# A change to a kernel

A Trainium2 kernel in raw Bass. Each change is traced through the code before it is run; then its result is given, and at the end why.

## The inputs

From the reference program:

~~~python
D_MODEL = 1024
BATCH = 1
SEQ = 512
DEPTH = 1
S5_WIDTH = D_MODEL // 2
S5_GROUP = 16
S5_GROUPS = S5_WIDTH // S5_GROUP
S5_STATE = 64
HGRN_WIDTH = D_MODEL // 2
HGRN_HEAD_DIM = 128
HGRN_HEADS = HGRN_WIDTH // HGRN_HEAD_DIM
HGRN_CHUNK = 64
PEER_HEADS = 8
PEER_TOPK = 16
PEER_NKEYS = 128
PEER_NEXPERTS = PEER_NKEYS * PEER_NKEYS
PEER_QDIM = 256
PEER_TOKEN_BLOCK = 128
IN_COLS = S5_WIDTH + 4 * HGRN_WIDTH + 2 * D_MODEL
DEEPNORM_ALPHA = (2.0 * DEPTH) ** 0.25
DEEPNORM_BETA = (8.0 * DEPTH) ** -0.25
LN_EPS = 1e-5
RMS_EPS = 1e-6
kernel_name = "hybrid_s5_hgrn2_peer_deepnorm"
~~~

The reference program's inputs, by name, type and shape:

~~~text
x: float32 [1, 512, 1024]
w_in: float32 [1, 1024, 4608]
s5_lam_re: float32 [1, 32, 64]
s5_lam_im: float32 [1, 32, 64]
s5_b_re: float32 [1, 32, 64, 16]
s5_b_im: float32 [1, 32, 64, 16]
s5_c_re: float32 [1, 32, 16, 64]
s5_c_im: float32 [1, 32, 16, 64]
s5_d: float32 [1, 32, 16]
s5_log_step: float32 [1, 32]
s5_w_glu: float32 [1, 512, 512]
s5_b_glu: float32 [1, 512]
hgrn_lb_logits: float32 [2, 512]
hgrn_gnorm_w: float32 [1, 512]
w_pa: float32 [1, 512, 1024]
w_pb: float32 [1, 512, 1024]
w_o: float32 [1, 1024, 1024]
ln1_g: float32 [1, 1024]
ln1_b: float32 [1, 1024]
peer_w_q: float32 [1, 1024, 2048]
peer_sub_keys: float32 [1, 8, 2, 128, 128]
peer_u: float32 [1, 16384, 1024]
peer_v: float32 [1, 16384, 1024]
ln2_g: float32 [1, 1024]
ln2_b: float32 [1, 1024]
~~~

## The kernel

This version passes the check below. Parts that the changes do not touch are left out, as marked.

~~~python
from contextlib import ExitStack
import numpy as np
import concourse.bass as bass
from concourse import mybir
ALU = mybir.AluOpType
ACT = mybir.ActivationFunctionType
F32 = mybir.dt.float32
U32 = mybir.dt.uint32
U8 = mybir.dt.uint8
AX_X = mybir.AxisListType.X
P = 128
T = 512
D = 1024
NT = T // P
KD = D // P
W2 = 512
CH = W2 // P
G, NS, GH, L = 32, 64, 16, 8
NC = T // L
SCAN = 6
LEVELS = 7
# ... lines 22 to 27 stand in the diff
RMS_EPS = 1e-6
LOW = -3.0e38
ROUND = 1.5 * 2.0 ** 23
TWO_PI_A, TWO_PI_B, TWO_PI_C = 6.28125, 1.93500518798828125e-3, 3.0199159819e-7
PI = 3.1415925
CHUNK = 256
RING = 4
U_S5, U_F, U_Q, U_V, U_G, U_GA, U_GB, U_END = 0, 4, 8, 12, 16, 20, 28, 36
COL = {"u": 0, "q": 512, "f": 1024, "v": 1536, "g": 2048, "ga": 2560, "gb": 3584}
CHUNK_COLS = [COL[n] + CHUNK * i for n, m in
              (("u", 2), ("f", 2), ("q", 2), ("v", 2), ("g", 2), ("ga", 4), ("gb", 4)) for i in range(m)]
def hybrid_layer(nc, x, xT, w_in, lam_re, lam_im, b_re, b_im, c_re, c_im, d_skip, log_step, w_glu, b_glu,
                 lb_logits, gnorm, w_pa, w_pb, w_o, ln1_g, ln1_b, w_pq, keysT, peer_u, peer_v, ln2_g, ln2_b,
                 square_consts, sign_consts, iota16, level_masks, out):
    with ExitStack() as ctx:
        def sb(name, shape, dt=F32):
            return ctx.enter_context(nc.sbuf_tensor(name, shape, dt))
        def sem(name):
            return ctx.enter_context(nc.semaphore(name))
        arena = sb("arena", [P, 200 * 256])
        def part(kb, shape):
            n = int(np.prod(shape))
            v = arena[:, int(kb * 256):int(kb * 256) + n]
            if len(shape) == 1:
                return v
            names = "abcd"[:len(shape)]
            return v.rearrange(f"p ({' '.join(names)}) -> p {' '.join(names)}", **dict(zip(names, shape)))
        ring = part(0, [RING, KD, CHUNK])
        qT, fT, vS, gT = (part(32 + 8 * i, [CH, T]) for i in range(4))
        xTs = part(128, [KD, T])
        sga = part(144, [KD, T])
        sgb = part(160, [KD, T])
        WinT = part(64, [G, P])
        Toe = part(80, [G, P])
        Wout = part(96, [G, L + 1, GH])
        Uc = part(114, [G, NC])
        wtmp = part(122, [8, L + 1, GH])
        Ksb = part(144, [G, P])
# ... lines 66 to 71 stand in the diff
        scan2 = part(72, [G, NC])
        Yc = part(64, [G, NC])
        wglu = part(72, [CH, W2])
# ... lines 75 to 81 stand in the diff
        K0T = part(112, [CH, NT, P])
        sc = part(120, [CH, T])
        oT = fT
        wpa = part(64, [CH, D])
        wpb = part(80, [CH, D])
        wo = part(96, [KD, D])
        mT = part(176, [KD, T])
        x1 = part(128, [NT, D])
        yac = part(144, [NT, D])
        g1, b1 = part(160, [D]), part(164, [D])
        xin = [part(168, [D]), part(172, [D])]
# ... lines 93 to 125 left out
        ident, JT, mean = sq[:, 0, :], sq[:, 1, :], sq[:, 2, :]
        sgn2 = sb("sgn2", [P, 2])
        sgn, nsgn = sgn2[:, 0:1], sgn2[:, 1:2]
        iot = sb("iot", [P, K])
        masks = sb("masks", [P, LEVELS + 1, P], U8)
        eps = sb("eps", [P, 2])
        dsk = sb("dsk", [P, CH])
        bgl = sb("bgl", [P, CH])
        gnw = sb("gnw", [P, CH])
        lbl = sb("lbl", [P, 2, CH])
        lbs = sb("lbs", [P, 4, CH])
        lb, olb = lbs[:, 0, :], lbs[:, 1, :]
        cp = sb("cp", [P, 2, SCAN, G])
        state = part(96, [CH, P])
        stats = sb("stats", [P, 2, 6])
        mv = sb("mv", [P, 2])
        rstd = sb("rstd", [P, 2])
# ... lines 143 to 157 stand in the diff
        s_js = sem("s_js"); s_t1 = sem("s_t1"); s_su = sem("s_su")
        s_y = sem("s_y"); s_yc = sem("s_yc"); s_yT = sem("s_yT"); s_yd = sem("s_yd"); s_yg = sem("s_yg")
        s_glu = sem("s_glu"); s_wg = sem("s_wg"); s_z = sem("s_z"); s_ya = sem("s_ya")
        s_lbe = sem("s_lbe"); s_f = sem("s_f"); s_lf = sem("s_lf"); s_b = sem("s_b");
        s_df = sem("s_df"); s_de = sem("s_de"); s_qk = sem("s_qk"); s_sp = sem("s_sp"); s_sc = sem("s_sc")
# ... lines 163 to 169 stand in the diff
        m_x1c = sem("m_x1c"); m_xp = sem("m_xp"); m_xe = sem("m_xe"); m_q = sem("m_q"); m_qe = sem("m_qe")
        m_qt = sem("m_qt"); m_qte = sem("m_qte"); m_s = sem("m_s"); m_tk = sem("m_tk")
        m_tv = sem("m_tv"); m_ex = sem("m_ex"); m_idx = sem("m_idx")
        m_gU = [sem(f"m_gU{i}") for i in range(NBUF)]
        m_gV = [sem(f"m_gV{i}") for i in range(NBUF)]
        m_dot = sem("m_dot"); m_ge = sem("m_ge"); m_co = sem("m_co"); m_dg = sem("m_dg")
        m_v = sem("m_v"); m_ya = sem("m_ya")
        s_ln2 = sem("s_ln2"); s_l2v = sem("s_l2v"); s_l2s = sem("s_l2s"); s_res = sem("s_res"); s_out = sem("s_out")
        N_PAR = 4 + 8 + 2 + 4
        N_CST = 4
        block = ctx.enter_context(nc.Block())
        def kp(w):
# ... lines 182 to 217 stand in the diff
                sp.dma_start(wq[:, k], w_pq[k * P:(k + 1) * P, :]).then_inc(s_wq, 16)
            sp.wait_ge(s_o, CH * NT)
            sp.wait_ge(s_k0e, CH)
# ... lines 221 to 227 stand in the diff
            sp.wait_ge(s_m, KD)
            sp.dma_start(g1, ln1_g.partition_broadcast(P)).then_inc(s_ln, 16)
            sp.dma_start(b1, ln1_b.partition_broadcast(P)).then_inc(s_ln, 16)
            for i in range(NT):
                if i >= 2:
                    sp.wait_ge(s_x1r, 2 * (i - 1))
                sp.dma_start(xin[i % 2], x[i * P:(i + 1) * P, :]).then_inc(s_xi[i % 2], 16)
            sp.wait_ge(m_dot, K * BLOCKS)
            sp.dma_start(g2, ln2_g.partition_broadcast(P)).then_inc(s_ln2, 16)
            sp.dma_start(b2, ln2_b.partition_broadcast(P)).then_inc(s_ln2, 16)
            for i in range(NT):
                sp.wait_ge(s_res, i + 1)
                sp.dma_start(out[i * P:(i + 1) * P, :], yac[:, i]).then_inc(s_out, 16)
            sp.wait_ge(s_out, 16 * NT)
        @block.gpsimd
        def _(pool):
            pool.memset(eps[:, 0:1], LN_EPS).then_inc(s_cst, 8)
            pool.memset(eps[:, 1:2], RMS_EPS).then_inc(s_cst, 8)
# ... lines 246 to 256 stand in the diff
                n = GH * (L - tau)
                pool.dma_start(Toe[GH * tau:GH * tau + GH, :, GH * tau:P], Ksb[0:GH, :, 0:n]).then_inc(s_toe, 16)
            for lv in range(SCAN):
                w = 1 << lv
                for j in range(4):
                    gs = slice(8 * j, 8 * j + 8)
# ... lines 263 to 265 left out
                    else:
                        pool.wait_ge(s_su, 4 * (lv - 1) + j + 1)
                    pool.tensor_tensor(scan1[:, gs, w:], S[:, gs, 0:NC - w],
# ... lines 269 to 279 stand in the diff
            def gather_u(n, par, k):
                if k == 0:
                    until(m_idx, n + 1)
# ... lines 283 to 302 left out
            pool.wait_ge(s_mix, 2 * NT)
# ... lines 304 to 310 left out
        def _(act):
            count = [0]
            def chain(ins):
# ... lines 314 to 319 stand in the diff
            act.activation(lbs[:, 2:4, :], lbs[:, 2:4, :], ACT.Exp).then_inc(s_lbe, 1)
            act.wait_ge(s_ath, 1)
            act.activation(sm(6), sm(4), ACT.Exp).then_inc(s_trig, 1)
            act.wait_ge(s_ath, 2)
            act.activation(sm(7), sm(5), ACT.Sin, scale=0.5).then_inc(s_trig, 1)
            act.activation(sm(8), sm(5), ACT.Sin).then_inc(s_trig, 1)
            def unit(m):
                act.wait_ge(s_proj, m + 1)
                bank = PS[:, m % 2]
                if m < U_F:
                    act.activation(uT[:, m], bank.rearrange("p (c t) -> p t c", t=L), ACT.Copy).then_inc(s_pev, 1)
                elif m < U_Q:
                    act.activation(fT[:, m - U_F], bank, ACT.Sigmoid).then_inc(s_pev, 1)
                elif m < U_V:
                    act.activation(qT[:, m - U_Q], bank, ACT.Silu).then_inc(s_pev, 1)
                elif m < U_G:
                    c, th = (m - U_V) // 2, (m - U_V) % 2
                    act.activation(vS[:, 2 * th:2 * th + 2, CHUNK * c:CHUNK * c + CHUNK],
                                   bank.rearrange("p (a c) -> p a c", a=2), ACT.Copy).then_inc(s_pev, 1)
                elif m < U_GA:
                    act.activation(gT[:, m - U_G], bank, ACT.Silu).then_inc(s_pev, 1)
                elif m < U_GB:
                    if m == U_GA:
                        act.wait_ge(s_toe, 16 * L)
                    act.activation(sga[:, m - U_GA], bank, ACT.Sigmoid).then_inc(s_pev, 1)
                else:
                    if m == U_GB:
                        act.wait_ge(s_wout, 4)
                    act.activation(sgb[:, m - U_GB], bank, ACT.Sigmoid).then_inc(s_pev, 1)
            for m in range(U_S5, U_V):
                unit(m)
            for q in range(8):
                act.wait_ge(s_wtp, q + 1)
                act.activation(WinT[:, 4 * q:4 * q + 4, :], PS[:, 2 + q % 2].rearrange("p (a b) -> p a b", a=4),
                               ACT.Copy).then_inc(s_wev, 1)
            for q in range(8):
# ... lines 356 to 395 stand in the diff
                act.wait_ge(s_x1, i + 1)
                act.activation(yac[:, i], x1[:, i], ACT.Copy, scale=ALPHA).then_inc(s_y0, 1)
            def prepare(n, par):
# ... lines 399 to 402 left out
                src = x1[:, tile, :] if isinstance(n, int) else \
                    x1[:, bass.ds(tile, 1), :].rearrange("p a d -> p (a d)")
                act.activation(x1c[par], src, ACT.Copy).then_inc(m_x1c, 1)
            def prepare_rest(n):
                for h in range(2):
                    act.wait_ge(m_xp, 2 * n + h + 1)
                    act.activation(x1Tc[:, 4 * h:4 * h + 4], PS[:, h].rearrange("p (a b) -> p a b", a=4),
                                   ACT.Copy).then_inc(m_xe, 1)
                act.wait_ge(m_q, n + 1)
                act.activation(qs, PS[:, 2, 0:256], ACT.Copy).then_inc(m_qe, 1)
                act.wait_ge(m_qt, n + 1)
                act.activation(qTs, PS[:, 3, 0:256].rearrange("p (a b) -> p a b", a=2), ACT.Copy).then_inc(m_qte, 1)
            def softmax_exp(n):
                act.wait_ge(m_tv, n + 1)
                act.activation(ex, tv, ACT.Exp, bias=nmax[:, 0:1], accum_out=esum[:, 0:1]).then_inc(m_ex, 1)
            def diagonals(n, par):
# ... lines 419 to 421 left out
                for k in range(K):
                    act.activation(diag[:, k], ident, ACT.Copy, scale=coef[par][:, k:k + 1]).then_inc(m_dg, 1)
            def gelu(n, par):
                act.wait_ge(m_dot, K * (n + 1))
                act.activation(ga16, acts[par][:, :], ACT.Gelu_apprx_tanh).then_inc(m_ge, 1)
# ... lines 427 to 435 left out
            act.wait_ge(s_x1, NT)
            act.wait_ge(s_mix, 2 * NT)
# ... lines 438 to 448 left out
            for i in range(NT):
                act.wait_ge(s_l2v, i + 1)
                act.activation(rstd[:, 0:1], mv[:, 1:2], ACT.Sqrt, bias=eps[:, 0:1]).then_inc(s_l2s, 1)
# ... lines 452 to 459 stand in the diff
                if m >= 2:
                    pe.wait_ge(s_pev, m - 1)
                w = ring[:, (m // 2) % RING]
                if U_V <= m < U_G:
                    for a in range(2):
                        t = 2 * (m % 2) + a
                        for k in range(KD):
                            last = pe.matmul(PS[:, m % 2, CHUNK * a:CHUNK * a + CHUNK],
# ... lines 468 to 473 stand in the diff
            for m in range(U_S5, U_V):
                unit(m)
            pe.wait_ge(s_cst, 16 * N_CST)
            for q in range(8):
                pe.wait_ge(s_wnat, q // 2 + 1)
                if q >= 2:
                    pe.wait_ge(s_wev, q - 1)
                for a in range(4):
                    last = pe.transpose(PS[:, 2 + q % 2, a * P:(a + 1) * P],
                                        Wnat[q // 2 % 2][:, 4 * (q % 2) + a].rearrange("p l h -> p (l h)"), ident)
                last.then_inc(s_wtp, 1)
            pe.wait_ge(s_wout, 4)
            for q in range(8):
                pe.wait_ge(s_wev, min(8, 7 + q))
                if q >= 2:
                    pe.wait_ge(s_kev, q - 1)
                for a in range(4):
                    g = 4 * q + a
# ... lines 492 to 506 stand in the diff
                        pe.wait_ge(s_S, j + 1)
# ... lines 508 to 515 stand in the diff
                c0 = (g % 8) * NC
                pe.matmul(PS[:, 4 + g // 8, c0:c0 + NC], Toe[:, g], Uc[:, g], start=True, stop=False,
                          skip_group_check=True)
                last = pe.matmul(PS[:, 4 + g // 8, c0 + 1:c0 + NC],
                                 Wout[:, g, 1:L + 1, :].rearrange("p l h -> p (l h)"),
# ... lines 521 to 535 stand in the diff
                    if lv:
                        pe.wait_ge(s_sc, CH * (lv - 1) + h + 1)
                    for i in range(NT):
                        ts = slice(i * P, (i + 1) * P)
                        if lv < LEVELS:
                            lhs = rhs = dec[lv % 2][:, h, ts]
                        else:
# ... lines 543 to 554 stand in the diff
                ts = slice(i * P, (i + 1) * P)
                for h in range(CH):
                    hs = slice(h * P, (h + 1) * P)
                    if i:
                        pe.wait_ge(s_st, CH * (i - 1) + h + 1)
# ... lines 560 to 587 stand in the diff
                        pe.wait_ge(s_m, KD)
# ... lines 589 to 595 stand in the diff
                pe.wait_ge(m_x1c, n + 1)
                for h in range(2):
                    if not (isinstance(n, int) and n == 0):
                        pe.wait_ge(m_xe, 2 * (n - 1) + h + 1)
                    for a in range(4):
                        c = (4 * h + a) * P
                        last = pe.transpose(PS[:, h, a * P:(a + 1) * P], x1c[par][:, c:c + P], ident)
# ... lines 603 to 646 left out
            pe.wait_ge(s_wq, 16 * KD)
            pe.wait_ge(s_key, 16)
            pe.wait_ge(s_x1r, 2 * NT)
# ... lines 650 to 661 left out
        def _(dve):
            count = [0]
            def chain(ins):
                count[0] += 1
                ins.then_inc(s_dve, 1)
                dve.wait_ge(s_dve, count[0])
            def tt(o, a, b, op):
                return dve.tensor_tensor(o, a, b, op)
# ... lines 670 to 676 left out
            dve.wait_ge(s_par, 16 * N_PAR)
            chain(tt(lb, lbl[:, 0, :], lbl[:, 1, :], ALU.max))
            tt(lbs[:, 2, :], lbl[:, 0, :], lb, ALU.subtract)
            tt(lbs[:, 3, :], lbl[:, 1, :], lb, ALU.subtract).then_inc(s_lbe, 1)
            dve.wait_ge(s_dt, 1)
            tt(sm(4), sm(0), sm(3), ALU.mult).then_inc(s_ath, 1)
# ... lines 683 to 688 left out
            dve.tensor_scalar(sm(5), sm(5), PI, -PI, ALU.min, ALU.max).then_inc(s_ath, 1)
# ... lines 690 to 718 left out
            chain(tt(BB, X, wr, ALU.mult))
            chain(tt(tmp, Xs, wi, ALU.mult))
            chain(tt(BB, BB, tmp, ALU.add))
            chain(tt(BBs, Xs, wr, ALU.mult))
            chain(tt(tmp, X, wi, ALU.mult))
            chain(tt(BBs, BBs, tmp, ALU.subtract))
            chain(dve.tensor_scalar(CX, CX, nsgn, None, ALU.mult))
            for lo, n in ((1, 1), (2, 2), (4, 4)):
                def power(a, k0, kn):
                    return a[:, :, k0:k0 + kn]
                t3 = Wnat[1].rearrange("p a l h -> p (a l h)")[:, 0:G * n].rearrange("p (g k) -> p g k", g=G)
# ... lines 730 to 735 stand in the diff
                a, b = cp[:, 0, lv - 1, :], cp[:, 1, lv - 1, :]
                cmul(cp[:, 0, lv, :], cp[:, 1, lv, :], a, b, a, b, sm(7))
# ... lines 738 to 767 stand in the diff
            chain(last)
            for lv in range(SCAN):
                w = 1 << lv
                for j in range(4):
                    gs = slice(8 * j, 8 * j + 8)
                    js = PS[:, 4 + j].rearrange("p (a b) -> p a b", a=8)
                    dve.wait_ge(s_js, 4 * lv + j + 1)
                    chain(tt(scan2[:, gs, w:], js[:, :, 0:NC - w],
                             cp[:, 1, lv, gs].unsqueeze(2).to_broadcast([P, 8, NC - w]), ALU.mult))
                    dve.wait_ge(s_t1, 4 * lv + j + 1)
                    chain(tt(scan2[:, gs, w:], scan2[:, gs, w:], scan1[:, gs, w:], ALU.add))
                    tt(S[:, gs, w:], S[:, gs, w:], scan2[:, gs, w:], ALU.add).then_inc(s_su, 1)
            dve.wait_ge(s_y, 4)
            chain(dve.tensor_scalar(kT, fT, -1.0, 1.0, ALU.mult, ALU.add))
            dve.engine_nop().then_inc(s_f, 1)
            dve.memset(sc, 0.0)
            ones = dec[0][:, 0, 0:P]
            chain(dve.memset(ones, 1.0))
            dve.wait_ge(s_lf, 1)
            for h in range(CH):
                for i in range(NT):
# ... lines 789 to 795 stand in the diff
                                                yT[:, m].rearrange("p t c -> p (t c)"), ALU.mult, ALU.add)
            last.then_inc(s_yd, 1)
            def level(lv):
# ... lines 799 to 801 left out
                o = dec[lv % 2].rearrange("p h (n a b) -> p (h n) a b", a=2, b=B)
                if lv >= 2:
                    dve.wait_ge(s_sp, CH * (lv - 1))
                ref = v[:, :, 0, B - 1:B].to_broadcast([P, nb, B])
                tt(o[:, :, 0, :], ref, v[:, :, 0, :], ALU.subtract)
                tt(o[:, :, 1, :], v[:, :, 1, :], ref, ALU.subtract).then_inc(s_df, 1)
            def keyed(lv):
# ... lines 809 to 812 left out
                dve.wait_ge(s_de, lv + 1)
                tt(o[:, :, 0, :], o[:, :, 0, :], k4[:, :, 0, :], ALU.mult)
                tt(o[:, :, 1, :], o[:, :, 1, :], q4[:, :, 1, :], ALU.mult).then_inc(s_qk, 1)
            def place(lv):
                for h in range(CH):
                    dve.wait_ge(s_sp, CH * lv + h + 1)
                    dve.copy_predicated(sc[:, h].rearrange("p (a b) -> p a b", a=NT),
                                        masks[:, lv, :].unsqueeze(1).to_broadcast([P, NT, P]),
                                        PS[:, 4 + h].rearrange("p (a b) -> p a b", a=NT)).then_inc(s_sc, 1)
            dve.wait_ge(s_msk, 1)
# ... lines 823 to 825 left out
            for lv in range(LEVELS):
                if lv + 1 < LEVELS:
                    keyed(lv + 1)
                else:
                    dve.engine_nop().then_inc(s_qk, 1)
# ... lines 831 to 839 stand in the diff
            dve.engine_nop().then_inc(s_df, 1)
            b4 = bT.rearrange("p h (i t) -> p (h i) t", t=P)
            tt(dec[0].rearrange("p h (i t) -> p (h i) t", t=P), b4[:, :, P - 1:P].to_broadcast([P, CH * NT, P]),
               b4, ALU.subtract).then_inc(s_df, 1)
            dve.wait_ge(s_df, LEVELS + 2)
            dve.wait_ge(s_de, LEVELS + 1)
            chain(dve.tensor_copy(bT[:, 0, 0:CH * NT].rearrange("p (h i) -> p h i", h=CH),
                                  dec[1].rearrange("p h (i t) -> p h i t", t=P)[:, :, :, P - 1]))
# ... lines 848 to 875 stand in the diff
                    dve.bn_stats(stats[:, e, :], src[:, 512 * e:512 * e + 512])
                chain(dve.engine_nop())
                dve.bn_aggr(mv[:, :], stats[:, :, :].rearrange("p a b -> p (a b)")).then_inc(vsem, 1)
                dve.wait_ge(ssem, i + 1)
                chain(dve.reciprocal(rstd[:, 1:2], rstd[:, 0:1]))
                chain(dve.tensor_scalar(dst, src, mv[:, 0:1], rstd[:, 1:2], ALU.subtract, ALU.mult))
                chain(tt(dst, dst, g, ALU.mult))
                tt(dst, dst, b, ALU.add).then_inc(done, 1)
            dve.wait_ge(s_ln, 32)
            for i in range(NT):
                dve.wait_ge(s_xi[i % 2], 16 * (i // 2 + 1))
# ... lines 887 to 893 stand in the diff
            dve.wait_ge(s_y0, NT)
            dve.wait_ge(s_cst, 16 * N_CST)
# ... lines 896 to 903 left out
            def retrieve(n, par):
# ... lines 905 to 914 left out
                dve.engine_nop().then_inc(m_tk, 1)
# ... lines 916 to 923 left out
                full = [P, 2, K, K]
# ... lines 925 to 945 left out
            def add_values(n, par):
# ... lines 947 to 950 left out
                tt(row, row, PS[:, 4 + 2 * par:6 + 2 * par].rearrange("p a b -> p (a b)"), ALU.add).then_inc(m_ya, 1)
# ... lines 952 to 986 left out
def shape_constants():
    i = np.arange(P)
    ident = np.eye(P, dtype=np.float32)
# ... lines 990 to 992 left out
    mean = np.full((P, P), 1.0 / P, np.float32)
# ... lines 994 to 997 left out
    for lv in range(LEVELS):
# ... lines 999 to 1034 left out
~~~

## The check

Each version is built for the chip and then run in the instruction-level simulator with its race detector on. The run must end, and the outputs must be finite and agree with the reference within bounds. A version can fail by a data race, a semaphore race, a deadlock, NaN or inf, wrong values, a read of memory that it has not written, or a refusal by the build. The simulator fills memory that was never written with NaN and refuses most reads of bytes that still belong to an earlier tile. The race detector takes semaphore waits and drains, with what follows from them, as order. Queue order serves between TensorE's matmuls and transposes, except in the row-tile case below; on another engine it does not order a compute instruction's write after an earlier compute instruction's read, whatever the distance. It also counts as data races, when nothing orders them, two engines on one PSUM bank and 32-partition quadrant, reads included; two matmuls from different row tiles of one tiling mode into one bank and quadrant; and two Pool instructions in which different Q7 cores both read or both write the same 16 partitions, the cores being counted from each operand's start partition. A wait on an engine's compute instruction covers its earlier compute instructions. Most reads of SBUF or PSUM bytes last written under another tensor's name are refused, padding included.

## Change 1, to the kernel above

~~~diff
--- before.py
+++ after.py
@@ -22,6 +22,7 @@
 HEADS = 8
 K = 16
 BLOCKS = NT * HEADS
+FILL_SCAN, FILL_Y, FILL_LEVEL, GLU_AT = (2, 2, 2, 1, 1, 1), 3, (2, 1, 1, 1, 1, 1, 1, 0), 2
 NBUF = 8
 ALPHA = 2.0 ** 0.25
 LN_EPS = 1e-5
@@ -66,6 +67,7 @@
         X, Xs, CX, CXs, BB, BBs = (part(160 + 2 * i, [G, GH]) for i in range(6))
         small = part(172, [G * 32])
         Wnat = [part(176 + 4 * i, [8, L, GH]) for i in range(2)]
+        wsum = part(192, [8, L, GH])
         uT = part(184, [CH, L, NC])
         S = part(176, [G, NC])
         scan1 = part(64, [G, NC])
@@ -75,7 +77,9 @@
         yT = part(176, [CH, L, NC])
         zT = part(184, [CH, L, NC])
         yaT = part(192, [CH, T])
-        masks_in = part(196, [LEVELS + 1, P])
+        masks_in = part(60, [LEVELS + 1, P])
+        rpw = part(196, [2, G, L])
+        rpr, rpi = rpw[:, 0], rpw[:, 1]
         kT = part(80, [CH, T])
         bT = part(88, [CH, T])
         dec = [part(96, [CH, T]), part(104, [CH, T])]
@@ -143,15 +147,19 @@
         PS = ctx.enter_context(nc.psum_tensor("PS", [P, 8, 512], F32))
         def sm(i):
             return small[:, G * i:G * (i + 1)]
+        zU = nc.dram_tensor("zU", [CH, P, L, NC], F32, kind="Internal").ap()
+        zY = nc.dram_tensor("zY", [CH, P, L, NC], F32, kind="Internal").ap()
+        def by_step(z, tau):
+            return z.rearrange("q (j h) t c -> h t (q j) c", h=GH)[:, tau]
         pw = small[:, G * 10:G * 10 + 2 * G * (L + 1)].rearrange("p (a g k) -> p a g k", a=2, g=G)
         prw, piw = pw[:, 0], pw[:, 1]
-        s_cst = sem("s_cst"); s_msk = sem("s_msk"); s_par = sem("s_par"); s_xT = sem("s_xT")
+        s_cst = sem("s_cst"); s_msk = sem("s_msk"); s_par = sem("s_par"); s_xT = [sem(f"s_xT{i}") for i in range(4)]; s_zu = sem("s_zu"); s_zy = sem("s_zy"); s_pow = sem("s_pow"); s_pam = sem("s_pam")
         s_w = [sem(f"s_w{i}") for i in range(RING)]
         s_proj = sem("s_proj"); s_pev = sem("s_pev")
         s_dve = sem("s_dve")
         s_act = sem("s_act")
         s_dt = sem("s_dt"); s_ath = sem("s_ath"); s_trig = sem("s_trig")
-        s_wnat = sem("s_wnat"); s_wtp = sem("s_wtp"); s_wev = sem("s_wev")
+        s_wnat = sem("s_wnat"); s_wp = sem("s_wp"); s_wtp = sem("s_wtp"); s_wev = sem("s_wev")
         s_wout = sem("s_wout"); s_kps = sem("s_kps"); s_kev = sem("s_kev")
         s_toe0 = sem("s_toe0"); s_toe = sem("s_toe"); s_uc = sem("s_uc")
         s_sin = sem("s_sin"); s_S = sem("s_S"); s_cp = sem("s_cp")
@@ -163,7 +171,7 @@
         s_k0p = sem("s_k0p"); s_k0e = sem("s_k0e"); s_o = sem("s_o"); s_kv = sem("s_kv"); s_st = sem("s_st")
         s_oe = sem("s_oe"); s_ms = sem("s_ms"); s_rt = sem("s_rt"); s_yb = sem("s_yb")
         s_wab = sem("s_wab"); s_wbb = sem("s_wbb"); s_wo = sem("s_wo")
-        s_pa = sem("s_pa"); s_m = sem("s_m"); s_mix = sem("s_mix"); s_x1r = sem("s_x1r")
+        s_pa = sem("s_pa"); s_pb = sem("s_pb"); s_m = sem("s_m"); s_mix = sem("s_mix"); s_x1r = sem("s_x1r")
         s_ln = sem("s_ln"); s_xi = [sem(f"s_xi{i}") for i in range(2)]; s_lv = sem("s_lv"); s_ls = sem("s_ls")
         s_x1 = sem("s_x1"); s_y0 = sem("s_y0")
         s_wq = sem("s_wq"); s_key = sem("s_key")
@@ -182,36 +190,23 @@
             return w.rearrange("(k p) n -> p k n", p=P)
         @block.sync
         def _(sp):
-            for half in range(2):
-                rows = slice(NS * half, NS * half + NS)
-                sp.dma_start(sm(0)[rows, :], lam_re).then_inc(s_par, 16)
-                sp.dma_start(sm(1)[rows, :], lam_im).then_inc(s_par, 16)
-                sp.dma_start(X[rows], (b_re, b_im)[half]).then_inc(s_par, 16)
-                sp.dma_start(Xs[rows], (b_im, b_re)[half]).then_inc(s_par, 16)
-                sp.dma_start(CX[rows], (c_re, c_im)[half]).then_inc(s_par, 16)
-                sp.dma_start(CXs[rows], (c_im, c_re)[half]).then_inc(s_par, 16)
-            sp.dma_start(sm(2), log_step.partition_broadcast(P)).then_inc(s_par, 16)
-            sp.dma_start(lbl[:, :, :], lb_logits).then_inc(s_par, 16)
-            sp.dma_start(dsk[:, :], d_skip).then_inc(s_par, 16)
-            sp.dma_start(bgl[:, :], b_glu).then_inc(s_par, 16)
-            sp.dma_start(gnw[:, :], gnorm).then_inc(s_par, 16)
-            sp.dma_start(sgn2[:, :], sign_consts).then_inc(s_par, 16)
-            sp.dma_start(xTs, kp(xT)).then_inc(s_xT, 16)
             def load_chunk(c):
                 if c >= RING:
                     sp.wait_ge(s_proj, 2 * (c - RING) + 2)
                 col = CHUNK_COLS[c]
                 sp.dma_start(ring[:, c % RING], kp(w_in[:, col:col + CHUNK])).then_inc(s_w[c % RING], 16)
             load_chunk(0)
+            for i in range(4):
+                sp.dma_start(xTs[:, 2 * i:2 * i + 2], kp(xT)[:, 2 * i:2 * i + 2]).then_inc(s_xT[i], 16)
+            load_chunk(1)
             sp.dma_start(sq[:, :, :], square_consts).then_inc(s_cst, 16)
             sp.dma_start(iot[:, :], iota16).then_inc(s_cst, 16)
             sp.dma_start(masks_in, level_masks).then_inc(s_cst, 16)
-            for c in range(1, len(CHUNK_COLS)):
+            for c in range(2, len(CHUNK_COLS)):
                 load_chunk(c)
             sp.wait_ge(s_su, 4 * SCAN)
             sp.dma_start(wglu, kp(w_glu)).then_inc(s_wg, 16)
             sp.wait_ge(s_glu, CH)
-            sp.wait_ge(s_yT, 16 * 64)
             sp.dma_start(wpa, kp(w_pa)).then_inc(s_wab, 16)
             sp.wait_ge(s_proj, U_END)
             for k in range(4):
@@ -221,7 +216,7 @@
             sp.wait_ge(s_st, CH * (NT - 1))
             sp.dma_start(wpb, kp(w_pb)).then_inc(s_wbb, 16)
             sp.dma_start(wo, kp(w_o)).then_inc(s_wo, 16)
-            sp.wait_ge(s_pa, 2 * KD)
+            sp.wait_ge(s_pb, KD)
             for k in range(4, KD):
                 sp.dma_start(wq[:, k], w_pq[k * P:(k + 1) * P, :]).then_inc(s_wq, 16)
             sp.dma_start(keys, keysT).then_inc(s_key, 16)
@@ -246,11 +241,27 @@
             pool.memset(Toe, 0.0).then_inc(s_toe0, 1)
             pool.wait_ge(s_cst, 16 * N_CST)
             pool.tensor_copy(masks[:, :, :], masks_in).then_inc(s_msk, 1)
-            pool.wait_ge(s_pev, U_S5 + 4)
-            for j in range(8):
-                for tau in range(L):
-                    pool.dma_start(Uc[GH * tau:GH * tau + GH].rearrange("p (q j) c -> p j q c", j=8)[:, j],
-                                   uT[GH * j:GH * j + GH, :, tau, :]).then_inc(s_uc, 16)
+            for q in range(CH):
+                pool.wait_ge(s_pev, U_S5 + q + 1)
+                pool.dma_start(zU[q], uT[:, q]).then_inc(s_zu, 16)
+            pool.wait_ge(s_zu, 16 * CH)
+            for tau in range(L):
+                pool.dma_start(Uc[GH * tau:GH * tau + GH], by_step(zU, tau)).then_inc(s_uc, 16)
+            pool.wait_ge(s_pow, 1)
+            for q in range(4):
+                gs = slice(8 * q, 8 * q + 8)
+                if q >= 2:
+                    pool.wait_ge(s_wtp, 2 * (q - 1))
+                full = [P, 8, L, GH]
+                bb = BB[:, gs, :].unsqueeze(2).to_broadcast(full)
+                bbs = BBs[:, gs, :].unsqueeze(2).to_broadcast(full)
+                pool.tensor_tensor(Wnat[q % 2], bb, rpr[:, gs].unsqueeze(3).to_broadcast(full), ALU.mult
+                                   ).then_inc(s_wp, 1)
+                pool.tensor_tensor(wsum, bbs, rpi[:, gs].unsqueeze(3).to_broadcast(full), ALU.mult
+                                   ).then_inc(s_wp, 1)
+                pool.wait_ge(s_wp, 2 * q + 2)
+                pool.tensor_tensor(Wnat[q % 2], Wnat[q % 2], wsum, ALU.add).then_inc(s_wnat, 1)
+                pool.wait_ge(s_wnat, q + 1)
             pool.wait_ge(s_toe0, 1)
             pool.wait_ge(s_kev, 8)
             for tau in range(L):
@@ -269,11 +280,10 @@
                                        cp[:, 0, lv, gs].unsqueeze(2).to_broadcast([P, 8, NC - w]),
                                        ALU.mult).then_inc(s_t1, 1)
             pool.wait_ge(s_yc, 4)
-            for j in range(8):
-                for tau in range(L):
-                    pool.dma_start(yT[GH * j:GH * j + GH, :, tau, :],
-                                   Yc[GH * tau:GH * tau + GH].rearrange("p (q j) c -> p j q c", j=8)[:, j]
-                                   ).then_inc(s_yT, 16)
+            for tau in range(L):
+                pool.dma_start(by_step(zY, tau), Yc[GH * tau:GH * tau + GH]).then_inc(s_zy, 16)
+            pool.wait_ge(s_zy, 16 * L)
+            pool.dma_start(yT, zY.rearrange("q p t c -> p q t c")).then_inc(s_yT, 16)
             def until(s, value):
                 pool.wait_ge(s, value)
                 pool.nop(nofuse=True)
@@ -314,6 +324,20 @@
                 count[0] += 1
                 ins.then_inc(s_act, 1)
                 act.wait_ge(s_act, count[0])
+            for half in range(2):
+                rows = slice(NS * half, NS * half + NS)
+                act.dma_start(sm(0)[rows, :], lam_re).then_inc(s_par, 16)
+                act.dma_start(sm(1)[rows, :], lam_im).then_inc(s_par, 16)
+                act.dma_start(X[rows], (b_re, b_im)[half]).then_inc(s_par, 16)
+                act.dma_start(Xs[rows], (b_im, b_re)[half]).then_inc(s_par, 16)
+                act.dma_start(CX[rows], (c_re, c_im)[half]).then_inc(s_par, 16)
+                act.dma_start(CXs[rows], (c_im, c_re)[half]).then_inc(s_par, 16)
+            act.dma_start(sm(2), log_step.partition_broadcast(P)).then_inc(s_par, 16)
+            act.dma_start(lbl[:, :, :], lb_logits).then_inc(s_par, 16)
+            act.dma_start(dsk[:, :], d_skip).then_inc(s_par, 16)
+            act.dma_start(bgl[:, :], b_glu).then_inc(s_par, 16)
+            act.dma_start(gnw[:, :], gnorm).then_inc(s_par, 16)
+            act.dma_start(sgn2[:, :], sign_consts).then_inc(s_par, 16)
             act.wait_ge(s_par, 16 * N_PAR)
             act.activation(sm(3), sm(2), ACT.Exp).then_inc(s_dt, 1)
             act.wait_ge(s_lbe, 1)
@@ -356,40 +380,51 @@
                 act.wait_ge(s_kps, q + 1)
                 act.activation(Ksb[0:GH, 4 * q:4 * q + 4, :],
                                PS[0:GH, 2 + q % 2].rearrange("p (a b) -> p a b", a=4), ACT.Copy).then_inc(s_kev, 1)
-            for m in range(U_V, U_GA):
-                unit(m)
             for j in range(4):
                 act.wait_ge(s_sin, j + 1)
                 act.activation(S[:, 8 * j:8 * j + 8, :], PS[:, 4 + j].rearrange("p (a b) -> p a b", a=8),
                                ACT.Copy).then_inc(s_S, 1)
-            for m in range(U_GA, U_END):
-                unit(m)
+            fill = list(range(U_V, U_END))
+            def fill_in(n):
+                for _ in range(n):
+                    unit(fill.pop(0))
+            fill_in(1 + sum(FILL_SCAN))
             for j in range(4):
                 act.wait_ge(s_y, j + 1)
                 act.activation(Yc[:, 8 * j:8 * j + 8, :], PS[:, 4 + j].rearrange("p (a b) -> p a b", a=8),
                                ACT.Copy).then_inc(s_yc, 1)
             act.wait_ge(s_f, 1)
             act.activation(fT, fT, ACT.Ln).then_inc(s_lf, 1)
-            act.wait_ge(s_yd, 1)
-            act.activation(yT, yT, ACT.Gelu_apprx_tanh).then_inc(s_yg, 1)
-            for m in range(CH):
-                act.wait_ge(s_glu, m + 1)
-                act.activation(zT[:, m], PS[:, m].rearrange("p (t c) -> p t c", t=L), ACT.Sigmoid,
-                               bias=bgl[:, m:m + 1]).then_inc(s_z, 1)
-            for lv in range(LEVELS + 2):
+            fill_in(FILL_Y)
+            for lv in range(LEVELS + 1):
+                if lv < LEVELS:
+                    act.wait_ge(s_df, lv + 1)
+                    act.activation(dec[lv % 2], dec[lv % 2], ACT.Exp).then_inc(s_de, 1)
+                if lv >= 1:
+                    fill_in(FILL_LEVEL[lv - 1])
+                if lv == 0:
+                    act.wait_ge(s_yd, 1)
+                    act.activation(yT, yT, ACT.Gelu_apprx_tanh).then_inc(s_yg, 1)
+                if lv - 1 == GLU_AT:
+                    for m in range(CH):
+                        act.wait_ge(s_glu, m + 1)
+                        act.activation(zT[:, m], PS[:, 2 + m % 2].rearrange("p (t c) -> p t c", t=L), ACT.Sigmoid,
+                                       bias=bgl[:, m:m + 1]).then_inc(s_z, 1)
+            fill_in(len(fill))
+            for lv in (LEVELS, LEVELS + 1):
                 act.wait_ge(s_df, lv + 1)
                 act.activation(dec[lv % 2], dec[lv % 2], ACT.Exp).then_inc(s_de, 1)
             for h in range(CH):
                 act.wait_ge(s_k0p, h + 1)
-                act.activation(K0T[:, h], PS[:, h].rearrange("p (a b) -> p a b", a=NT), ACT.Copy).then_inc(s_k0e, 1)
-            act.wait_ge(s_st, CH * (NT - 1))
+                act.activation(K0T[:, h], PS[:, 2 + h % 2].rearrange("p (a b) -> p a b", a=NT), ACT.Copy
+                               ).then_inc(s_k0e, 1)
             for h in range(CH):
                 act.wait_ge(s_o, CH * (NT - 1) + h + 1)
                 act.activation(oT[:, h], PS[:, 4 + h], ACT.Copy).then_inc(s_oe, 1)
                 act.activation(qT[:, h], PS[:, 4 + h], ACT.Square).then_inc(s_oe, 1)
             for h in range(CH):
                 act.wait_ge(s_ms, h + 1)
-                act.activation(qT[:, h], PS[:, h], ACT.Sqrt, bias=eps[:, 1:2]).then_inc(s_rt, 1)
+                act.activation(qT[:, h], PS[:, 2 + h % 2], ACT.Sqrt, bias=eps[:, 1:2]).then_inc(s_rt, 1)
             for i in range(NT):
                 act.wait_ge(s_lv, i + 1)
                 act.activation(rstd[:, 0:1], mv[:, 1:2], ACT.Sqrt, bias=eps[:, 0:1]).then_inc(s_ls, 1)
@@ -452,8 +487,6 @@
         @block.tensor
         def _(pe):
             def unit(m):
-                if m == 0:
-                    pe.wait_ge(s_xT, 16)
                 if m % 2 == 0:
                     c = m // 2
                     pe.wait_ge(s_w[c % RING], 16 * (c // RING + 1))
@@ -468,6 +501,8 @@
                                              xTs[:, k, t * P:(t + 1) * P], w[:, k], start=k == 0, stop=k == KD - 1)
                 else:
                     for k in range(KD):
+                        if m == 0 and k % 2 == 0:
+                            pe.wait_ge(s_xT[k // 2], 16)
                         last = pe.matmul(PS[:, m % 2], w[:, k, (m % 2) * P:(m % 2 + 1) * P], xTs[:, k],
                                          start=k == 0, stop=k == KD - 1)
                 last.then_inc(s_proj, 1)
@@ -492,15 +527,17 @@
                     last = pe.matmul(PS[0:GH, 2 + q % 2, a * P:(a + 1) * P], BB[:, g, :],
                                      Wout[:, g, 0:L, :].rearrange("p l h -> p (l h)"), start=True, stop=True)
                 last.then_inc(s_kps, 1)
-            for m in range(U_V, U_GA):
-                unit(m)
-            pe.wait_ge(s_uc, 16 * 64)
+            pe.wait_ge(s_uc, 16 * L)
             for g in range(G):
                 last = pe.matmul(PS[:, 4 + g // 8, (g % 8) * NC:(g % 8 + 1) * NC], WinT[:, g], Uc[:, g],
                                  start=True, stop=True)
                 if g % 8 == 7:
                     last.then_inc(s_sin, 1)
-            fill = list(range(U_GA, U_END))
+            fill = list(range(U_V, U_END))
+            def fill_in(n):
+                for _ in range(n):
+                    unit(fill.pop(0))
+            fill_in(1)
             for lv in range(SCAN):
                 for j in range(4):
                     if lv == 0:
@@ -508,8 +545,7 @@
                     else:
                         pe.wait_ge(s_su, 4 * (lv - 1) + j + 1)
                     pe.matmul(PS[:, 4 + j], JT, S[:, 8 * j:8 * j + 8, :], start=True, stop=True).then_inc(s_js, 1)
-                for _ in range(3 if lv < SCAN - 1 else 1):
-                    unit(fill.pop(0))
+                fill_in(FILL_SCAN[lv])
             pe.wait_ge(s_toe, 16 * L)
             for g in range(G):
                 pe.wait_ge(s_su, 4 * (SCAN - 1) + g // 8 + 1)
@@ -521,15 +557,18 @@
                                  S[:, g, 0:NC - 1], start=False, stop=True, skip_group_check=True)
                 if g % 8 == 7:
                     last.then_inc(s_y, 1)
-            pe.wait_ge(s_wg, 16)
-            pe.wait_ge(s_yg, 1)
-            pe.wait_ge(s_pev, U_END)
-            for m in range(CH):
-                for k in range(CH):
-                    last = pe.matmul(PS[:, m], wglu[:, k, m * P:(m + 1) * P],
-                                     yT[:, k].rearrange("p t c -> p (t c)"), start=k == 0, stop=k == CH - 1)
-                last.then_inc(s_glu, 1)
+            fill_in(FILL_Y)
             pe.wait_ge(s_yc, 4)
+            def glu():
+                pe.wait_ge(s_wg, 16)
+                pe.wait_ge(s_yg, 1)
+                for m in range(CH):
+                    if m >= 2:
+                        pe.wait_ge(s_z, m - 1)
+                    for k in range(CH):
+                        last = pe.matmul(PS[:, 2 + m % 2], wglu[:, k, m * P:(m + 1) * P],
+                                         yT[:, k].rearrange("p t c -> p (t c)"), start=k == 0, stop=k == CH - 1)
+                    last.then_inc(s_glu, 1)
             for lv in range(LEVELS + 1):
                 pe.wait_ge(s_qk, lv + 1)
                 for h in range(CH):
@@ -543,12 +582,32 @@
                             lhs, rhs = kT[:, h, ts], qT[:, h, ts]
                         last = pe.matmul(PS[:, 4 + h, ts], lhs, rhs, start=True, stop=True)
                     last.then_inc(s_sp, 1)
+                fill_in(FILL_LEVEL[lv])
+                if lv == GLU_AT:
+                    glu()
+            fill_in(len(fill))
+            def project(j, w, y, done):
+                for k in range(CH):
+                    last = pe.matmul(PS[:, j % 2], w[:, k, j * P:(j + 1) * P], y[:, k],
+                                     start=k == 0, stop=k == CH - 1)
+                last.then_inc(done, 1)
+            def project_a(j):
+                if j == 0:
+                    pe.wait_ge(s_wab, 16)
+                    pe.wait_ge(s_ya, CH)
+                    pe.wait_ge(s_pev, U_END)
+                if j >= 2:
+                    pe.wait_ge(s_pam, j - 1)
+                project(j, wpa, yaT, s_pa)
+            project_a(0)
             pe.wait_ge(s_qk, LEVELS + 3)
-            pe.wait_ge(s_z, CH)
             for h in range(CH):
+                if h >= 2:
+                    pe.wait_ge(s_k0e, h - 1)
                 for i in range(NT):
-                    last = pe.transpose(PS[:, h, i * P:(i + 1) * P], dec[0][:, h, i * P:(i + 1) * P], ident)
+                    last = pe.transpose(PS[:, 2 + h % 2, i * P:(i + 1) * P], dec[0][:, h, i * P:(i + 1) * P], ident)
                 last.then_inc(s_k0p, 1)
+            project_a(1)
             pe.wait_ge(s_sc, CH * (LEVELS + 1))
             pe.wait_ge(s_k0e, CH)
             for i in range(NT):
@@ -560,28 +619,30 @@
                         pe.matmul(PS[:, 4 + h, ts], state[:, h], dec[1][:, h, ts], start=True, stop=False)
                     pe.matmul(PS[:, 4 + h, ts], vS[:, i, hs], sc[:, h, ts], start=i == 0, stop=True
                               ).then_inc(s_o, 1)
-                    if i < NT - 1:
-                        pe.matmul(PS[:, h, 0:P], K0T[:, h, i], vS[:, i, hs], start=True, stop=True
-                                  ).then_inc(s_kv, 1)
+                if i < NT - 1:
+                    for h in range(CH):
+                        hs = slice(h * P, (h + 1) * P)
+                        last = pe.matmul(PS[:, 3, hs], K0T[:, h, i], vS[:, i, hs], start=True, stop=True)
+                    last.then_inc(s_kv, 1)
+                    project_a(2 + i)
+            project_a(5)
             for h in range(CH):
                 pe.wait_ge(s_oe, 2 * h + 2)
-                pe.matmul(PS[:, h], mean, qT[:, h], start=True, stop=True).then_inc(s_ms, 1)
-            pe.wait_ge(s_wab, 16)
-            pe.wait_ge(s_ya, CH)
+                if h >= 2:
+                    pe.wait_ge(s_rt, h - 1)
+                pe.matmul(PS[:, 2 + h % 2], mean, qT[:, h], start=True, stop=True).then_inc(s_ms, 1)
+            project_a(6)
+            project_a(7)
+            pe.wait_ge(s_wbb, 16)
+            pe.wait_ge(s_yb, CH)
+            for j in range(KD):
+                if j < 2:
+                    pe.wait_ge(s_pam, KD - 1 + j)
+                else:
+                    pe.wait_ge(s_m, j - 1)
+                project(j, wpb, oT, s_pb)
+            pe.wait_ge(s_wo, 16)
             pe.wait_ge(s_oe, 2 * CH)
-            pe.wait_ge(s_rt, CH)
-            for j in range(KD):
-                for a, (w, y) in enumerate(((wpa, yaT), (wpb, oT))):
-                    if j == 0 and a == 1:
-                        pe.wait_ge(s_wbb, 16)
-                        pe.wait_ge(s_yb, CH)
-                    if j >= 2:
-                        pe.wait_ge(s_m, j - 1)
-                    for k in range(CH):
-                        last = pe.matmul(PS[:, 4 + 2 * (j % 2) + a], w[:, k, j * P:(j + 1) * P], y[:, k],
-                                         start=k == 0, stop=k == CH - 1)
-                    last.then_inc(s_pa, 1)
-            pe.wait_ge(s_wo, 16)
             for i in range(NT):
                 for e in range(2):
                     if i == 0 and e == 0:
@@ -589,7 +650,7 @@
                     if i >= 2:
                         pe.wait_ge(s_x1r, 2 * (i - 2) + e + 1)
                     for k in range(KD):
-                        last = pe.matmul(PS[:, 2 * (i % 2) + e], mT[:, k, i * P:(i + 1) * P],
+                        last = pe.matmul(PS[:, 4 + 2 * (i % 2) + e], mT[:, k, i * P:(i + 1) * P],
                                          wo[:, k, 512 * e:512 * e + 512], start=k == 0, stop=k == KD - 1)
                     last.then_inc(s_mix, 1)
             def queries(n, par):
@@ -730,6 +791,11 @@
                 br = prw[:, :, lo:lo + 1].to_broadcast([P, G, n])
                 bi = piw[:, :, lo:lo + 1].to_broadcast([P, G, n])
                 cmul(power(prw, lo + 1, n), power(piw, lo + 1, n), power(prw, 1, n), power(piw, 1, n), br, bi, t3)
+            for k in range(L):
+                dve.tensor_copy(rpr[:, :, L - 1 - k], prw[:, :, k])
+                last = dve.tensor_scalar(rpi[:, :, L - 1 - k], piw[:, :, k], sgn, None, ALU.mult)
+            chain(last)
+            dve.engine_nop().then_inc(s_pow, 1)
             dve.tensor_copy(cp[:, 0, 0, :], prw[:, :, L])
             chain(dve.tensor_copy(cp[:, 1, 0, :], piw[:, :, L]))
             for lv in range(1, SCAN):
@@ -738,30 +804,12 @@
             dve.engine_nop().then_inc(s_cp, 1)
             for q in range(4):
                 gs = slice(8 * q, 8 * q + 8)
-                if q >= 2:
-                    dve.wait_ge(s_wtp, 2 * (q - 1))
-                wt = wtmp[:, :, 0:L, :]
-                full = [P, 8, L, GH]
-                prb = prw[:, gs, 0:L].unsqueeze(3).to_broadcast(full)
-                pib = piw[:, gs, 0:L].unsqueeze(3).to_broadcast(full)
-                bb = BB[:, gs, :].unsqueeze(2).to_broadcast(full)
-                bbs = BBs[:, gs, :].unsqueeze(2).to_broadcast(full)
-                rev = Wnat[q % 2]
-                for k in range(L):
-                    one = [P, 8, GH]
-                    tt(rev[:, :, L - 1 - k, :], BB[:, gs, :], prw[:, gs, k].unsqueeze(2).to_broadcast(one), ALU.mult)
-                    tt(wt[:, :, L - 1 - k, :], BBs[:, gs, :], piw[:, gs, k].unsqueeze(2).to_broadcast(one), ALU.mult)
-                chain(dve.engine_nop())
-                chain(dve.tensor_scalar(wt, wt, sgn, None, ALU.mult))
-                chain(tt(rev, rev, wt, ALU.add))
-                dve.engine_nop().then_inc(s_wnat, 1)
-                for k in range(L + 1):
-                    one = [P, 8, GH]
-                    tt(Wout[:, gs, k, :], CX[:, gs, :], prw[:, gs, k].unsqueeze(2).to_broadcast(one), ALU.mult)
-                    tt(wtmp[:, :, k, :], CXs[:, gs, :], piw[:, gs, k].unsqueeze(2).to_broadcast(one), ALU.mult)
-                chain(dve.engine_nop())
-                chain(tt(Wout[:, gs], Wout[:, gs], wtmp, ALU.subtract))
-                dve.engine_nop().then_inc(s_wout, 1)
+                full = [P, 8, L + 1, GH]
+                chain(tt(Wout[:, gs], CX[:, gs, :].unsqueeze(2).to_broadcast(full),
+                         prw[:, gs].unsqueeze(3).to_broadcast(full), ALU.mult))
+                chain(tt(wtmp, CXs[:, gs, :].unsqueeze(2).to_broadcast(full),
+                         piw[:, gs].unsqueeze(3).to_broadcast(full), ALU.mult))
+                tt(Wout[:, gs], Wout[:, gs], wtmp, ALU.subtract).then_inc(s_wout, 1)
             dve.wait_ge(s_pev, U_Q)
             for h in range(CH):
                 last = dve.tensor_scalar(fT[:, h], fT[:, h], olb[:, h:h + 1], lb[:, h:h + 1], ALU.mult, ALU.add)
@@ -789,7 +837,7 @@
                     ts = slice(i * P, (i + 1) * P)
                     last = dve.tensor_tensor_scan(bT[:, h, ts], ones, fT[:, h, ts], 0.0, ALU.mult, ALU.add)
             chain(last)
-            dve.wait_ge(s_yT, 16 * 64)
+            dve.wait_ge(s_yT, 16)
             for m in range(CH):
                 last = dve.scalar_tensor_tensor(yT[:, m].rearrange("p t c -> p (t c)"),
                                                 uT[:, m].rearrange("p t c -> p (t c)"), dsk[:, m:m + 1],
@@ -831,9 +879,11 @@
                 place(lv)
                 if lv + 2 < LEVELS:
                     level(lv + 2)
-            for m in range(CH):
-                dve.wait_ge(s_z, m + 1)
-                tt(yaT[:, m].rearrange("p (c t) -> p t c", t=L), yT[:, m], zT[:, m], ALU.mult).then_inc(s_ya, 1)
+                if lv == GLU_AT + 1:
+                    for m in range(CH):
+                        dve.wait_ge(s_z, m + 1)
+                        tt(yaT[:, m].rearrange("p (c t) -> p t c", t=L), yT[:, m], zT[:, m], ALU.mult
+                           ).then_inc(s_ya, 1)
             place(LEVELS)
             dve.wait_ge(s_sp, CH * (LEVELS + 1))
             chain(dve.tensor_copy(dec[1], bT))
@@ -848,28 +898,38 @@
             tt(dec[1], dec[1], qT, ALU.mult).then_inc(s_qk, 1)
             dve.wait_ge(s_de, LEVELS + 2)
             tt(dec[0], dec[0], kT, ALU.mult).then_inc(s_qk, 1)
+            def gate_a(j):
+                dve.wait_ge(s_pa, j + 1)
+                tt(sga[:, j], PS[:, j % 2], sga[:, j], ALU.mult).then_inc(s_pam, 1)
+            gate_a(0)
+            gate_a(1)
             dve.wait_ge(s_k0p, CH)
             for i in range(NT - 1):
                 for h in range(CH):
-                    dve.wait_ge(s_kv, CH * i + h + 1)
+                    kv = PS[:, 3, h * P:(h + 1) * P]
+                    dve.wait_ge(s_kv, i + 1)
                     if i == 0:
-                        dve.tensor_copy(state[:, h], PS[:, h, 0:P]).then_inc(s_st, 1)
+                        dve.tensor_copy(state[:, h], kv).then_inc(s_st, 1)
                     else:
                         dve.wait_ge(s_o, CH * i + h + 1)
                         dve.scalar_tensor_tensor(state[:, h], state[:, h], bT[:, 0, h * NT + i:h * NT + i + 1],
-                                                 PS[:, h, 0:P], ALU.mult, ALU.add).then_inc(s_st, 1)
+                                                 kv, ALU.mult, ALU.add).then_inc(s_st, 1)
+                gate_a(2 + i)
+            gate_a(5)
+            for h in range(CH):
+                last = dve.tensor_scalar(gT[:, h], gT[:, h], gnw[:, h:h + 1], None, ALU.mult)
+            chain(last)
             for h in range(CH):
                 dve.wait_ge(s_oe, 2 * h + 1)
                 dve.wait_ge(s_rt, h + 1)
-                chain(dve.tensor_scalar(gT[:, h], gT[:, h], gnw[:, h:h + 1], None, ALU.mult))
                 chain(dve.reciprocal(qT[:, h], qT[:, h]))
                 chain(tt(oT[:, h], oT[:, h], qT[:, h], ALU.mult))
                 tt(oT[:, h], oT[:, h], gT[:, h], ALU.mult).then_inc(s_yb, 1)
+            gate_a(6)
+            gate_a(7)
             for j in range(KD):
-                dve.wait_ge(s_pa, 2 * j + 2)
-                pa, pb = PS[:, 4 + 2 * (j % 2)], PS[:, 4 + 2 * (j % 2) + 1]
-                tt(sga[:, j], pa, sga[:, j], ALU.mult)
-                chain(tt(sgb[:, j], pb, sgb[:, j], ALU.mult))
+                dve.wait_ge(s_pb, j + 1)
+                chain(tt(sgb[:, j], PS[:, j % 2], sgb[:, j], ALU.mult))
                 tt(mT[:, j], sga[:, j], sgb[:, j], ALU.add).then_inc(s_m, 1)
             def norm(src, dst, g, b, vsem, ssem, i, done):
                 for e in range(2):
@@ -887,7 +947,7 @@
                 for e in range(2):
                     es = slice(512 * e, 512 * e + 512)
                     dve.wait_ge(s_mix, 2 * i + e + 1)
-                    dve.scalar_tensor_tensor(x1[:, i, es], xin[i % 2][:, es], ALPHA, PS[:, 2 * (i % 2) + e],
+                    dve.scalar_tensor_tensor(x1[:, i, es], xin[i % 2][:, es], ALPHA, PS[:, 4 + 2 * (i % 2) + e],
                                              ALU.mult, ALU.add).then_inc(s_x1r, 1)
                 dve.wait_ge(s_x1r, 2 * i + 2)
                 norm(x1[:, i], x1[:, i], g1, b1, s_lv, s_ls, i, s_x1)
~~~

### Trace

1. Hunks in order.
- Fill constants are added.
- `wsum` is at 192 KB. `masks_in` moves from 196 to 60. `rpw` is at 196.
- DRAM `zU`, `zY` and `by_step` are added, with semaphores `s_xT[4]`, `s_zu`, `s_zy`, `s_pow`, `s_pam`, `s_wp`, `s_pb`.
- Parameter loads move from sync to scalar. xT is split in four. The sync `s_yT` wait goes.
- Pool routes uT and Yc through DRAM and builds Wnat.
- ACT and PE interleave units 12..35 with scan, y and levels. The GLU moves to banks 2/3 after level 2.
- K0T and ms use banks 2/3, kv uses bank 3, projections a and b use banks 0/1, and the output mix uses banks 4-7.
- DVE gains the reversed powers and wide Wout operations, places yaT inside the level loop, and adds `gate_a`.

2. Does `masks_in` (60..64) meet `gT` (56..64)? Only Pool's masks copy reads `masks_in`. ACT writes gT at units 16..19, after `s_sin`. PE's sin matmuls come after its wait on `s_wnat`, raised by Pool `tensor_tensor` instructions later than the copy. A wait on those covers the copy, so the region is free.

3. New space. `wsum` is 8*8*16 = 1024 floats, 192..196. `rpw` is 2*32*8 = 512 floats, 196..198. uT ends at 192, so only `yaT` (192..200) overlaps. Its DVE write waits for `s_z`, downstream of PE's `s_wnat` waits. Other areas in lines 93-125 are left out and are not judged.

4. DRAM layout. In `by_step`, q has stride 128*512 = 65536 and j has 16*512 = 8192. Since 8*8192 = 65536, `(q j)` merges. For each tau the view is [16, 32, 64], as is `Uc[GH*tau:...]`, and g = 8q+j as before. The four zU stores total 64 on `s_zu`, waited in full before the loads. The eight zY stores total 128, waited before the single `yT` load. The DMA page asks for exactly such full-count waits. tau 0..7 by h 0..15 by 32 groups fills zY. DVE waits for `s_yT` 16, PE for `s_uc` 128.

5. Could the `yT` load overwrite S (both 176..184) too early? Pool first waits `s_yc` 4, which follows `s_y` 4, hence PE's last read of S. Could `wpa` (64..80) overwrite Yc with the `s_yT` wait gone? `s_glu` follows `s_yg`, `s_yd`, then `s_yT`, then `s_zy` 128. The Yc reads are finished.

6. Wnat. DVE writes eight reversed columns, chains the last, then raises `s_pow`; the scratch `t3` in Wnat[1] is last used before that. Pool q=0 writes Wnat[0] and wsum, waits `s_wp` 2, adds, waits `s_wnat` 1. q=2 waits `s_wtp` 2, so transposes 0 and 1 have read Wnat[0]. q=3 waits 4. The sum BBs*(pi*sgn) equals the former value. All operands are SBUF fp32 with three free dimensions, and the Q7 cores keep their native partitions. `sgb` later overwrites BB and BBs; Pool's reads precede `s_wnat` 4, which PE and thus ACT follow.

7. Wout: the subtraction is no longer chained. Does the next `wtmp` write race its read? The next group's first product is chained, and that wait covers the earlier subtraction before `wtmp` is written. The order holds.

8. Fill counts. One unit, then 2+2+2+1+1+1 = 9, gives m=12..21; ACT takes `1 + sum` = 10. Then 3 give m=22..24. PE level 0 gives 25, 26, level 1 gives 27, level 2 gives 28, levels 3..6 give 29..32, and the rest are 33..35. ACT uses `FILL_LEVEL[lv - 1]` in the same order. At m=20 ACT waits `s_toe` 128; Pool's Toe stores need only `s_kev` 8, already produced.

9. Does the GLU stall on `wglu`? Sync must finish 18 chunks first. The last, c=17, waits `s_proj` 2*13+2 = 28. At the GLU PE has finished 29 units, so it loads; `s_su` 24 is met and wglu follows. GLU m=2 needs `s_z` 1. ACT reaches that at lv=3, needing `s_df` 4. That comes from DVE's level(3) after place(1), with `s_sp` 8 and `s_de` 3, both earlier. ACT's unit 28 was issued by PE before the GLU. DVE's keyed(3) gets `s_de` 4 before the sigmoid reads, and yaT comes after place(3), whose PE level follows the GLU. No cycle.

10. Later levels: ACT's lv=7 pass has no `s_df` wait and does unit 32, matching PE's level 6. PE's unit 33 waits `s_pev` 32, supplied by units through 31. ACT then drains 33..35 before waiting on `s_df` 8 and 9. `s_qk` totals 7+1+2 = 10, the K0 transposes' wait.

11. Banks 2/3: GLU m≥2 waits `s_z` m-1. K0 transposes follow project_a(0), which waits `s_ya` 4 and hence every `s_z`; this replaces the removed wait. h=2 waits `s_k0e` 1. kv writes bank 3 after `s_k0e` 4. Round i=1 first waits `s_st` 1..4, so DVE has read all four slices, and DVE reads only after `s_kv` i+1. Each start clears the bank's written-bits, yet no slice accumulates later, so the PSUM rule does no harm. ms h=1 follows `s_st` 12; ms h=2 waits `s_rt` 1.

12. Banks 0/1: project_a(0) waits `s_pev` 36; a(2) waits `s_pam` 1, a(7) waits 6. b(0) waits 7, b(1) waits 8, b(2) waits `s_m` 1. DVE gates 0 and 1 precede state 0, and PE issues a(1) before the kv work. a(2+i) needs gate i, earlier on DVE. a(5) needs gate 3; gate 5 precedes normalization, with a(5) before ms. Gates 6/7 follow it, with a(6)/a(7) after ms. No wait loop appears.

13. Output mix on banks 4..7 waits `s_oe` 8 and, for i≥2, the proper `s_x1r`. Early `gT` scaling follows gate_a, whose projections follow `s_pev` 36. ACT's removed `s_st` wait is implied by `s_o` 13+, because PE's i=3 round waits `s_st` 9..12. `mT` (176..192) starts after `s_pb`, which depends on `s_yb` and so on DVE's earlier yT/zT reads. Wq's second half waits `s_pb` 8, after all oT reads. Parameter loads still total 18 increments before the ACT and DVE waits.

14. No fault is found. The riskiest new access is the kv product in bank 3, closed by `pe.wait_ge(s_st, CH * (i - 1) + h + 1)`. The tightest progress point is the GLU's wglu wait, with 29 projections against 28 required. Left-out region definitions and helper bodies leave some doubt. The forecast is a pass.

Verdict before the run: it passes the check (chance of passing: 84 in 100).

### Result

The version passed the check.

## Why change 1 passed

A near version failed with a data race:

~~~text
PsumBankConflict: PSUM bank conflict (core 0): DVE READ(PS) and the earlier PE WRITE(PS) both use PSUM bank 3, partitions 0-31, and nothing orders them: the earlier instruction is PE instruction #680 and engine DVE is only synchronized with PE instructions through #674.
Prior Instruction I-2343 :  PE Matmult out=[dt.float32@PS_set+1920:[[4096, 128], [1, 128]]] in=[dt.float32@arena_set+12672:[[51200, 128], [1, 128]], dt.float32@arena_set+30208:[[51200, 128], [1, 128]]] start_tensor_calc=True stop_tensor_calc=True tile_size=(128, 128) tile_position=(0, 0)  update:S[s_kv]++1
[cut]
~~~

From that version to this one:

~~~diff
--- before.py
+++ after.py
@@ -620,8 +620,9 @@
                     pe.matmul(PS[:, 4 + h, ts], vS[:, i, hs], sc[:, h, ts], start=i == 0, stop=True
                               ).then_inc(s_o, 1)
-                    if i < NT - 1:
-                        pe.matmul(PS[:, 3, hs], K0T[:, h, i], vS[:, i, hs], start=True, stop=True
-                                  ).then_inc(s_kv, 1)
                 if i < NT - 1:
+                    for h in range(CH):
+                        hs = slice(h * P, (h + 1) * P)
+                        last = pe.matmul(PS[:, 3, hs], K0T[:, h, i], vS[:, i, hs], start=True, stop=True)
+                    last.then_inc(s_kv, 1)
                     project_a(2 + i)
             project_a(5)
@@ -907,5 +908,5 @@
                 for h in range(CH):
                     kv = PS[:, 3, h * P:(h + 1) * P]
-                    dve.wait_ge(s_kv, CH * i + h + 1)
+                    dve.wait_ge(s_kv, i + 1)
                     if i == 0:
                         dve.tensor_copy(state[:, h], kv).then_inc(s_st, 1)
~~~

The weak place is PSUM bank 3. All four per-head kv products of a round now share it, at `PS[:, 3, hs]`, and DVE reads the same bank. Disjoint columns do not help. The check counts two engines on one bank and 32-partition quadrant, and the Trainium skill's PSUM page says such accesses collide on trn2.

In the near version each product raised `s_kv`, and DVE waited `CH * i + h + 1`. DVE could then read one head's slice while PE wrote the next. The message's PE write at offset 1920 is 3*512 + 384, so bank 3, head 3. Its operand offsets 30208 = 28672 + 1536 and 12672 = 12288 + 384 give h=3, i=0. DVE was ordered only through #674. In round 0 each head issues two matmuls and no wait, so #674 is likely the head 0 product and the read likely head 0's slice. The read itself is cut from the message.

Here `last.then_inc(s_kv, 1)` follows all four products and `dve.wait_ge(s_kv, i + 1)` precedes every read, so each read starts after the whole round. In the other direction, `pe.wait_ge(s_st, CH * (i - 1) + h + 1)` runs for all heads before the next round's products. `project_a` in between uses banks 0 and 1. Chip behaviour was not run.

The trace in hindsight. The forecast was right. Step 11 decided it: "DVE reads only after `s_kv` i+1", with `s_st` 1..4 before the next writes, closes both directions. Step 14 picked the right access but named only the `s_st` line, which guards the next round's writes. The race that the message reports lay in the `s_kv` half; in the near version the other direction was open too, since head 0's product of round 1 came after a wait for `s_st` 1 only.

Step 8 is false in "need only `s_kev` 8": the Toe stores also wait `s_toe0` 1 and stand behind Pool's earlier waits, among them `s_zu` 64, `s_pow` 1, `s_wp` up to 8 and `s_wnat` up to 4. Those are met by then.

Step 13 overstates "ACT's removed `s_st` wait is implied by `s_o` 13+": the removed wait was for `s_st` 12, while `s_o` 13 implies only `s_st` 9, and 12 follows only from `s_o` 16. Nothing that ACT touches there for an earlier head needs the full count: DVE's state updates use `state`, `bT` and bank 3, and ACT reads banks 4 to 7 and writes `oT` and `qT`.

Steps 3 and 14 left doubt over unprinted regions and helper bodies; the pass settles this for the simulator only.

To carry over. When several producers' slices are packed into one PSUM bank and 32-partition quadrant that another engine reads, and the writes of a round have no wait between them, check that the reader waits for the last write of the round, not its own slice's, and that the next round's first write waits for the last read.
